# A change to a kernel

A Trainium2 kernel in Tile for eight cores. Each change is traced through the code before it is run; then its result is given, and at the end why.

## The inputs

From the reference program:

~~~python
D_MODEL = 1024
BATCH = 1
SEQ = 1024
DEPTH = 1
CHUNK = 64
HEAD_DIM = 64
N_HEADS_SB = 8
N_HEADS_FOX = 8
D_SB = N_HEADS_SB * HEAD_DIM
D_FOX = N_HEADS_FOX * HEAD_DIM
D_FF = 4 * D_MODEL
Q_BLOCK = 128
N_IN = 3 * D_SB + 3 * D_FOX + N_HEADS_FOX
N_MOD = 6
EPS = 1e-6
kernel_name = "hybrid_stickbreak_forgetting_adaln_block"
_drawn_inputs = setup_float32
def setup_float32(seed: int = 0) -> dict:
    key = jax.random.key(0)
    ks = jax.random.split(key, 20)
    f32 = jnp.float32
    nrm = lambda k, shape, s: (jax.random.normal(k, shape, f32) * s)
    D = D_MODEL
    return {
        "x": nrm(ks[0], (BATCH, SEQ, D), 1.0),
        "c": nrm(ks[1], (BATCH, D), 1.0),
        "w_ada": nrm(ks[2], (DEPTH, D, N_MOD * D), 0.2 * D ** -0.5),
        "b_ada": nrm(ks[3], (DEPTH, N_MOD * D), 0.02),
        "g_mix": 1.0 + nrm(ks[4], (DEPTH, D), 0.02),
        "w_in": nrm(ks[5], (DEPTH, D, N_IN), D ** -0.5),
        "b_f": 3.0 + nrm(ks[6], (DEPTH, N_HEADS_FOX), 0.5),
        "w_gate": nrm(ks[7], (DEPTH, D, 2 * D), D ** -0.5),
        "b_gate": nrm(ks[8], (DEPTH, 2 * D), 0.02),
        "w_out_sb": nrm(ks[9], (DEPTH, D_SB, D), D_SB ** -0.5),
        "w_out_fox": nrm(ks[10], (DEPTH, D_FOX, D), D_FOX ** -0.5),
        "w_o": nrm(ks[11], (DEPTH, D, D), D ** -0.5),
        "g_mlp": 1.0 + nrm(ks[12], (DEPTH, D), 0.02),
        "w_ff1": nrm(ks[13], (DEPTH, D, D_FF), D ** -0.5),
        "b_ff1": nrm(ks[14], (DEPTH, D_FF), 0.02),
        "w_ff2": nrm(ks[15], (DEPTH, D_FF, D), D_FF ** -0.5),
        "b_ff2": nrm(ks[16], (DEPTH, D), 0.02),
        "g_final": 1.0 + nrm(ks[17], (D,), 0.02),
    }
def setup_float32(seed=0):
    import zlib
    import numpy as np
    out = dict(_drawn_inputs(seed))
    spreads = {}
    factors = {'g_mix': 8.0,
     'b_f': 5.929,
     'b_gate': 21.994,
     'g_mlp': 8.0,
     'b_ff1': 8.0,
     'b_ff2': 200.0,
     'g_final': 24.266}
    for name, (base, spread) in spreads.items():
        noise = np.random.default_rng([zlib.crc32(name.encode()), seed]).standard_normal(out[name].shape)
        drawn = base * np.exp(spread * noise) if base else spread * noise
        out[name] = __import__('jax').numpy.asarray(drawn.astype(out[name].dtype))
    for name, factor in factors.items():
        out[name] = (out[name] * factor).astype(out[name].dtype)
    return out
def setup_inputs():
    return {k: jnp.asarray(v).astype(jnp.bfloat16) for k, v in setup_float32(0).items()}
~~~

## The kernel

This version passes the check below.

~~~python
import concourse.bass as bass
from concourse import mybir
ALL = ("core_a", "core_b", "hbm")
BF = mybir.dt.bfloat16
F32 = mybir.dt.float32
HF = mybir.dt.float16
ACT = mybir.ActivationFunctionType
OP = mybir.AluOpType
AX = mybir.AxisListType
NEG = -1.0e30
EPS = 1e-6
ASC = 64.0
def input_shard_spec():
    return {
        "x": (None, ALL, None),
        "c": (None, ALL),
        "w_ada": (None, ALL, None),
        "b_f": (None, ALL),
    }
def kernel(tc, ins, outs):
    from contextlib import ExitStack
    nc = tc.nc
    rg = [list(range(8))]
    pid = nc.sync.partition_id()
    V, S, G, T = nc.vector, nc.scalar, nc.gpsimd, nc.tensor
    nosync = mybir.DependencyInfo(mybir.DependencyClass.NoSync, mybir.DependencyReason.DATA)
    sync = mybir.DependencyInfo(mybir.DependencyClass.Sync, mybir.DependencyReason.DATA)
    def after(later, earlier):
        for a in later:
            for b in earlier:
                tc.add_manual_dep(a.ins, b.ins.name, nosync, reason="order")
    ctx = ExitStack()
    with ctx:
        cst = ctx.enter_context(tc.sbuf_pool(name="cst", bufs=1))
        wk = ctx.enter_context(tc.sbuf_pool(name="wk", bufs=3))
        wp = ctx.enter_context(tc.sbuf_pool(name="wp", bufs=20))
        ps = ctx.enter_context(tc.psum_pool(name="ps", bufs=8))
        def psb(dt=F32, name="pt"):
            return ps.tile([128, 512 if dt == F32 else 1024], dt, name=name, tag="ps")
        def gather(out, in_):
            with tc.collective(replica_groups=rg, shared_outs=[out], sems=1) as cc:
                inc = cc.remote_dma_broadcast_einops(out, in_, remote_sem=cc.sems[0], repeat="R p f -> S p R f")
                cc.wait_inc(cc.sems[0], inc, acquire=[out])
        xs = cst.tile([128, 1024], BF, name="xs")
        wada = cst.tile([128, 6144], BF, name="wada", tag="B12")
        cvec = cst.tile([128, 1], BF, name="cvec")
        vrA = cst.tile([56, 128], BF, name="vrA")
        vrB = cst.tile([128, 128], BF, name="vrB")
        V.memset(vrB[:], 0.0)
        def vrow(t, r, nm, n, eng):
            return eng.dma_start(out=t[r:r + n, :], in_=ins[nm][0].rearrange("(a p) -> a p", p=128))
        warm = cst.tile([128, 1], F32, name="warm")
        V.memset(warm[:], 0.0)
        S.activation(warm[:], warm[:], ACT.Softplus)
        nc.sync.dma_start(out=xs[:], in_=ins["x"][0])
        nc.sync.dma_start(out=cvec[:], in_=ins["c"].rearrange("a p -> p a"))
        nc.sync.dma_start(out=wada[:, 0:1024], in_=ins["w_ada"][0, :, 0:1024])
        nc.sync.dma_start(out=wada[:, 1024:2048], in_=ins["w_ada"][0, :, 1024:2048])
        vrow(vrA, 0, "g_mix", 8, nc.sync)
        vrow(vrA, 8, "b_ada", 48, nc.sync)
        win = cst.tile([128, 8, 385], BF, name="win", tag="C6")
        wsrc = ins["w_in"][0].rearrange("(a p) n -> p a n", p=128)
        def win_load(slot, t):
            if slot == 6:
                return nc.sync.dma_start(out=win[:, :, 384:385], in_=wsrc[:, :, bass.ds(pid + 3072, 1)])
            return nc.sync.dma_start(out=win[:, :, slot * 64:slot * 64 + 64], in_=wsrc[:, :, bass.ds(pid * 64 + t * 512, 64)])
        win_load(4, 2)
        win_load(5, 5)
        win_load(6, 0)
        def tri(name, dt, fill, pattern, cm, op, inv):
            t = cst.tile([128, 128], dt, name=name)
            V.memset(t[:], inv)
            G.affine_select(out=t[:], in_=t[:], pattern=[[pattern, 128]], compare_op=op, fill=fill, base=0, channel_multiplier=cm)
            return t
        ident = tri("ident", BF, 1.0, 1, -1, OP.not_equal, 0.0)
        identh = cst.tile([128, 128], HF, name="identh")
        V.tensor_copy(identh[:], ident[:])
        identf = cst.tile([128, 128], F32, name="identf")
        V.tensor_copy(identf[:], ident[:])
        mhalf = cst.tile([128, 1], F32, name="mhalf")
        V.memset(mhalf[:], -0.5)
        triS = tri("triS", BF, 0.0, -1, 1, OP.is_gt, -1.0)
        triC = tri("triC", BF, 0.0, 1, -1, OP.is_ge, -1.0)
        cumF = tri("cumF", F32, 0.0, 1, -1, OP.is_ge, 1.0)
        mk_qk = tri("mk_qk", BF, NEG, -1, 1, OP.is_ge, 0.0)
        mk_kq = tri("mk_kq", BF, NEG, 1, -1, OP.is_ge, 0.0)
        zer = cst.tile([128, 512], HF, name="zer")
        V.memset(zer[:], 0.0)
        def keep_warm(n):
            p = psb()
            for _ in range(n):
                T.matmul(p[:], identh[:], zer[:], start=True, stop=True)
        vp = psb(BF)
        T.transpose(vp[:, 0:56], vrA[:], ident[0:56, 0:56])
        vcA = cst.tile([128, 56], F32, name="vcA")
        V.tensor_copy(vcA[:], vp[:, 0:56])
        gmixc = vcA[:, 0:8]
        V.tensor_scalar(vcA[:, 16:24], vcA[:, 16:24], 1.0, None, OP.add)
        V.tensor_scalar(vcA[:, 40:48], vcA[:, 40:48], 1.0, None, OP.add)
        V.tensor_scalar(vcA[:, 8:56], vcA[:, 8:56], 0.125, None, OP.mult)
        badac = vcA[:, 8:56]
        parts = {}
        def ada(lo, hi, nm):
            n = hi - lo
            p = psb()
            for t in range(lo, hi):
                T.matmul(p[:, t - lo:t - lo + 1], wada[:, t * 128:t * 128 + 128], cvec[:], start=True, stop=True)
            part = cst.tile([128, n], F32, name="adp" + nm)
            parts[nm] = V.tensor_tensor(part[:], p[:, 0:n], badac[:, lo:hi], OP.add)
            gat = cst.tile([128, 8, n], F32, name="adg" + nm)
            gather(gat[:], part[:])
            res = cst.tile([128, n], F32, name="adr" + nm)
            V.tensor_reduce(res[:], gat[:].rearrange("p r c -> p c r"), AX.X, OP.add)
            return res
        sq = wk.tile([128, 1024], F32, name="sq", tag="big", bufs=2)
        ssx = cst.tile([128, 1], F32, name="ssx")
        S.activation(sq[:], xs[:], ACT.Square, accum_out=ssx[:])
        mod1 = ada(0, 16, "a")
        B1 = mod1[:, 0:8]
        A1 = cst.tile([128, 8], F32, name="A1")
        V.tensor_tensor(A1[:], mod1[:, 8:16], gmixc, OP.mult)
        win_d = [win_load(*a) for a in ((0, 0), (1, 3), (2, 1), (3, 4))]
        def rstd_of(ssq, name):
            r = cst.tile([128, 1], F32, name=name)
            V.tensor_scalar(r[:], ssq, 1.0 / 1024, EPS, OP.mult, OP.add)
            G.tensor_tensor(r[:], r[:], mhalf[:], OP.pow)
            return r
        rx = rstd_of(ssx[:], "rx")
        xn = cst.tile([128, 1024], HF, name="xn", tag="D2")
        V.tensor_scalar(xn[:], xs[:], rx[:], None, OP.mult)
        hall = [cst.tile([128, 8, 4, 128], HF, name=f"hall{g}", tag=f"A8{g}") for g in range(2)]
        hown = [cst.tile([128, 4, 128], HF, name=f"hown{g}") for g in range(2)]
        for q in range(4):
            hp = psb(HF)
            for j in range(2):
                kk = q * 2 + j
                T.transpose(hp[:, j * 128:j * 128 + 128], xn[:, kk * 128:kk * 128 + 128], identh[:])
            for j in range(2):
                kk = q * 2 + j
                if q % 2:
                    last_h = S.activation(hown[kk // 4][:, kk % 4, :], hp[:, j * 128:j * 128 + 128], ACT.Identity, scale=A1[:, kk:kk + 1], bias=B1[:, kk:kk + 1])
                else:
                    last_hv = V.tensor_scalar(hown[kk // 4][:, kk % 4, :], hp[:, j * 128:j * 128 + 128], A1[:, kk:kk + 1], B1[:, kk:kk + 1], OP.mult, OP.add)
        for a in win_d[:2]:
            tc.add_manual_dep(a.ins, parts["a"].ins.name, sync, reason="gate")
        for a in win_d[2:]:
            tc.add_manual_dep(a.ins, last_h.ins.name, sync, reason="gate")
        keep_warm(16)
        with tc.collective(replica_groups=rg, shared_outs=[hall[0][:], hall[1][:]], sems=2) as cc:
            incs = []
            for g in range(2):
                incs.append(cc.remote_dma_broadcast_einops(hall[g][:].rearrange("p r k f -> p r (k f)"), hown[g][:].rearrange("p k f -> p (k f)"),
                                                           remote_sem=cc.sems[g], repeat="R p f -> S p R f"))
            for g in range(2):
                cc.wait_inc(cc.sems[g], incs[g], acquire=[hall[g][:]])
        def hx(k):
            return hall[k // 4][:, :, k % 4, :]
        gt1 = cst.tile([1, 1], HF, name="gt1")
        gate_h = V.tensor_copy(gt1[:], hall[1][0:1, 0, 0, 0:1])
        def gated(d, g):
            tc.add_manual_dep(d.ins, g.ins.name, sync, reason="gate")
            return d
        chain = []
        def load(dst, src, g=None):
            d = gated(nc.sync.dma_start(out=dst, in_=src), g or gate_h)
            if len(chain) >= 3:
                gated(d, chain[-3])
            chain.append(d)
            return d
        def stream(shape, srcs, name, g=None):
            t = wp.tile(shape, BF, name=name, tag="w")
            for dst, src in srcs(t):
                load(dst, src, g)
            return t
        def kcols(nm, k0, nk, c0, ncol, g=None):
            src = ins[nm][0].rearrange("(a p) n -> p a n", p=128)[:, k0:k0 + nk, c0:c0 + ncol]
            return stream([128, nk, ncol], lambda t: [(t[:], src)], f"{nm}_{k0}_{c0}", g)
        for r, nm, n in ((0, "b_gate", 16), (16, "g_mlp", 8), (24, "b_ff1", 32)):
            gated(vrow(vrB, r, nm, n, nc.sync), gate_h)
        bfb = cst.tile([128, 1], BF, name="bfb")
        load(bfb[:], ins["b_f"][0:1, :].to_broadcast([128, 1]))
        wg = [kcols("w_gate", 0, 8, i * 256, 256) for i in range(8)]
        load(wada[:, 2048:6144], ins["w_ada"][0, :, 2048:6144])
        wout = []
        for i in range(4):
            cs = slice(i * 256, i * 256 + 256)
            wout.append(stream([128, 8, 256], lambda t: [
                (t[0:64], ins["w_out_sb"][0].rearrange("(r d) n -> d r n", d=64)[:, :, cs]),
                (t[64:128], ins["w_out_fox"][0].rearrange("(r d) n -> d r n", d=64)[:, :, cs])], f"wout{i}"))
        wo = [kcols("w_o", 0, 8, i * 256, 256) for i in range(4)]
        b2b = cst.tile([128, 1024], BF, name="b2b")
        load(b2b[:], ins["b_ff2"][0:1, :].to_broadcast([128, 1024]))
        gfb = cst.tile([128, 1024], BF, name="gfb")
        load(gfb[:], ins["g_final"][:].unsqueeze(0).to_broadcast([128, 1024]))
        w1 = [kcols("w_ff1", 0, 8, i * 256, 256) for i in range(2)]
        ms = []
        ones = cst.tile([128, 128], BF, name="ones")
        ms.append(V.memset(ones[:], 1.0))
        onesh = cst.tile([128, 128], HF, name="onesh")
        ms.append(V.memset(onesh[:], 1.0))
        onesf = cst.tile([128, 128], F32, name="onesf")
        ms.append(V.memset(onesf[:], 1.0))
        qs = cst.tile([128, 1024], HF, name="qs", tag="E2")
        KS = cst.tile([128, 1024], HF, name="KS", tag="H2")
        qf = cst.tile([128, 1024], HF, name="qf", tag="F2")
        kf = cst.tile([128, 1024], HF, name="kf", tag="G2")
        ms.append(V.memset(qf[96:128, :], 0.0))
        ms.append(V.memset(KS[64:128, :], 0.0))
        ms.append(V.memset(qf[64:96, :], ASC))
        ms.append(V.memset(kf[64:96, :], 0.0))
        ms.append(V.memset(kf[96:128, :], ASC))
        vf = cst.tile([128, 8, 65], HF, name="vf")
        ms.append(V.memset(vf[:], 1.0))
        zero8 = cst.tile([128, 8], F32, name="zero8")
        ms.append(V.memset(zero8[:], 0.0))
        after(ms, [last_hv])
        pv = [psb() for _ in range(3)]
        pq = [psb() for _ in range(2)]
        pk = [psb() for _ in range(2)]
        vs = cst.tile([128, 8, 64], HF, name="vs")
        fraw = cst.tile([128, 8], F32, name="fraw")
        bff = cst.tile([128, 1], F32, name="bff")
        ge = cst.tile([128, 8], F32, name="ge")
        def proj_v(g):
            for i in range(8):
                for k in range(g * 4, g * 4 + 4):
                    T.matmul(pv[i // 3][:, (i % 3) * 129:(i % 3) * 129 + 129], hx(k)[:, i, :], win[:, k, 256:385],
                             start=(k == 0 and i % 3 == 0), stop=(k == 7), skip_group_check=True)
        def proj_qk(g, w):
            for h in range(2):
                for k in range(g * 4, g * 4 + 4):
                    T.matmul((pq, pk)[w][h][:], win[:, k, w * 128:w * 128 + 128], hx(k)[:, h * 4:h * 4 + 4, :], start=(k == 0), stop=(k == 7))
        proj_v(0)
        proj_qk(0, 0)
        proj_v(1)
        V.tensor_copy(bff[:], bfb[:])
        ph_sig, ph_sp, ph_exp = [], [], []
        pvv = [pv[b][:, 0:(3, 3, 2)[b] * 129].rearrange("p (j d) -> p j d", d=129) for b in range(3)]
        pvs = [slice(b * 3, min(b * 3 + 3, 8)) for b in range(3)]
        for b in range(3):
            V.tensor_scalar(fraw[:, pvs[b]], pvv[b][:, :, 128], bff[:], -1.0, OP.add, OP.mult)
        ph_sp.append(S.activation(ge[:], fraw[:], ACT.Softplus))
        for b in range(3):
            S.copy(vs[:, pvs[b], :], pvv[b][:, :, 0:64])
            S.copy(vf[:, pvs[b], 0:64], pvv[b][:, :, 64:128])
        gi = cst.tile([128, 8], F32, name="gi")
        V.tensor_tensor_scan(gi[:], ge[:], zero8[:], 0.0, OP.add, OP.add)
        V.tensor_tensor(gi[:], gi[:], ge[:], OP.subtract)
        proj_qk(1, 0)
        p = psb()
        T.matmul(p[:, 0:8], cumF[:], ge[:], start=True, stop=False)
        T.matmul(p[:, 0:8], onesf[:], gi[:], start=False, stop=True)
        def split3(src, n, nm):
            sp = cst.tile([128, n, 3], HF, name=nm)
            ra = cst.tile([128, n], F32, name=nm + "a")
            rb = cst.tile([128, n], F32, name=nm + "b")
            V.tensor_copy(sp[:, :, 0], src)
            V.tensor_tensor(ra[:], src, sp[:, :, 0], OP.subtract)
            V.tensor_copy(sp[:, :, 1], ra[:])
            V.tensor_tensor(rb[:], ra[:], sp[:, :, 1], OP.subtract)
            V.tensor_copy(sp[:, :, 2], rb[:])
            return sp
        nF = cst.tile([128, 8], F32, name="nF")
        V.tensor_scalar(nF[:], p[:, 0:8], 1.0 / ASC, None, OP.mult)
        fsp = split3(nF[:], 8, "fsp")
        for h in range(2):
            sl = slice(h * 512, h * 512 + 512)
            V.tensor_scalar(qs[:, sl], pq[h][:, :], 0.125, None, OP.mult)
            V.tensor_scalar(qf[0:64, sl], pq[h][64:128, :], 0.125, None, OP.mult)
        proj_qk(0, 1)
        for h in range(2):
            p = psb()
            for j in range(4):
                T.matmul(p[0:3, j * 128:j * 128 + 128], fsp[:, h * 4 + j, :], identh[:], start=True, stop=True)
            S.copy(kf[64:67, h * 512:h * 512 + 512], p[0:3, :])
        proj_qk(1, 1)
        S.copy(KS[0:64, 0:512], pk[0][0:64, :])
        V.tensor_copy(KS[0:64, 512:1024], pk[1][0:64, :])
        S.copy(kf[0:64, 0:512], pk[0][64:128, :])
        V.tensor_copy(kf[0:64, 512:1024], pk[1][64:128, :])
        tg = cst.tile([128, 16, 128], HF, name="tg")
        def gate(g, ph):
            p = psb()
            for j in range(4):
                n = g * 4 + j
                js = slice(j * 128, j * 128 + 128)
                for k in range(8):
                    T.matmul(p[:, js], wg[n // 2][:, k, (n % 2) * 128:(n % 2) * 128 + 128], hown[k // 4][:, k % 4, :], start=(k == 0), stop=False)
                T.matmul(p[:, js], vrB[:], ident[:, n:n + 1].to_broadcast([128, 128]), start=False, stop=True)
                if j % 2 or j == 3:
                    yield
            ph.append(S.activation(tg[:, g * 4:g * 4 + 4, :].rearrange("p a b -> p (a b)"), p[:], ACT.Sigmoid))
        g0 = gate(0, ph_sig)
        for _ in range(2):
            next(g0)
        off, tot = [], 0
        for i in range(8):
            off.append(tot)
            tot += (8 - i) * 128
        beta = cst.tile([128, tot], HF, name="beta", tag="BT")
        Lt = cst.tile([128, tot], BF, name="Lt", tag="LT")
        def sb_prep(dst, func, ph):
            for h in (1, 0):
                for i in range(4 * h + 3, -1, -1):
                    q0 = max(i, 4 * h) * 128
                    q1 = (4 * h + 4) * 128
                    n = q1 - q0
                    z = psb()
                    T.matmul(z[:, 0:n], KS[:, i * 128:i * 128 + 128], qs[:, q0:q1], start=True, stop=True)
                    o = off[i] + q0 - i * 128
                    ph.append(S.activation(dst[:, o:o + n], z[:, 0:n], func))
                    if i >= 4 * h:
                        G.affine_select(out=dst[:, o:o + 128], in_=dst[:, o:o + 128], pattern=[[1, 128]], compare_op=OP.is_gt, fill=0.0, base=0, channel_multiplier=-1)
                    yield
        ocat = cst.tile([128, 8, 128], HF, name="ocat", tag="I2")
        nm = cst.tile([128, 8], F32, name="nm")
        nm2 = cst.tile([128, 8, 2], F32, name="nm2")
        def fox_max():
            for jb in range(7, -1, -1):
                c, j = jb // 4, jb % 4
                for h in range(c + 1):
                    n = 512 if h < c else (j + 1) * 128
                    p = psb()
                    T.matmul(p[:, 0:n], qf[:, jb * 128:jb * 128 + 128], kf[:, h * 512:h * 512 + n], start=True, stop=(h < c))
                    if h == c:
                        T.matmul(p[:, j * 128:j * 128 + 128], ident[:], mk_qk[:], start=False, stop=True)
                    V.tensor_reduce(nm2[:, jb, h:h + 1], p[:, 0:n], AX.X, OP.max)
                    yield
        def fox_m():
            V.tensor_copy(nm[:, 0:4], nm2[:, 0:4, 0])
            V.tensor_tensor(nm[:, 4:8], nm2[:, 4:8, 0], nm2[:, 4:8, 1], OP.max)
            V.tensor_scalar(nm[:], nm[:], -1.0 / ASC, None, OP.mult)
            msp = split3(nm[:], 8, "msp")
            yield
            yield
            yield
            yield
            for c in range(2):
                p = psb()
                for j in range(4):
                    T.matmul(p[0:3, j * 128:j * 128 + 128], msp[:, c * 4 + j, :], identh[:], start=True, stop=True)
                V.tensor_copy(qf[96:99, c * 512:c * 512 + 512], p[0:3, :])
                yield
        def fox_s(c, i):
            q0 = max(i, 4 * c) * 128
            q1 = (4 * c + 4) * 128
            n = q1 - q0
            diag = i >= 4 * c
            p = psb()
            T.matmul(p[:, 0:n], kf[:, i * 128:i * 128 + 128], qf[:, q0:q1], start=True, stop=not diag)
            if diag:
                T.matmul(p[:, 0:128], ident[:], mk_kq[:], start=False, stop=True)
            w = wk.tile([128, 512], HF, name="pf", tag="pf", bufs=4)
            ph_exp.append(S.activation(w[:, 0:n], p[:, 0:n], ACT.Exp))
            return w
        def fox_av(c, i, O, w):
            q0 = max(i, 4 * c) * 128
            n = (4 * c + 4) * 128 - q0
            for j in range(n // 128):
                jb = q0 // 128 + j
                T.matmul(O[:, (jb - 4 * c) * 65:(jb - 4 * c) * 65 + 65], w[:, j * 128:j * 128 + 128], vf[:, i, :],
                         start=(i == 4 * c + 3), stop=(i == 0), skip_group_check=True)
        def fox_done(c, O):
            rs = cst.tile([128, 4], F32, name=f"rs{c}")
            Ov = O[:, 0:260].rearrange("p (j d) -> p j d", d=65)
            V.reciprocal(rs[:], Ov[:, :, 64])
            V.tensor_tensor(ocat[:, 4 * c:4 * c + 4, 64:128], Ov[:, :, 0:64], rs[:].unsqueeze(2).to_broadcast([128, 4, 64]), OP.mult)
        def sb_geo(c, i):
            q0 = max(i, 2 * c) * 128
            n = (2 * c + 2) * 128 - q0
            return q0 // 128, n, 256 - n, off[i] + q0 - i * 128
        def sb_p(c, i, P):
            jb, n, a, o = sb_geo(c, i)
            if i < 2 * c + 1:
                _, n1, a1, o1 = sb_geo(c, i + 1)
                T.matmul(P[:, a1:256], triC[:], Lt[:, o1:o1 + n1], start=False, stop=False, skip_group_check=True)
            T.matmul(P[:, a:256], triS[:], Lt[:, o:o + n], start=(i == 2 * c + 1), stop=False, skip_group_check=True)
            w = wk.tile([128, 256], HF, name="ws", tag="ws", bufs=8)
            ph_exp.append(S.activation(w[:, 0:n], P[:, a:256], ACT.Exp))
            V.tensor_tensor(w[:, 0:n], w[:, 0:n], beta[:, o:o + n], OP.mult)
            return w
        def sb_av(c, i, O, w):
            jb, n, a, o = sb_geo(c, i)
            for j in range(n // 128):
                T.matmul(O[:, (jb + j) * 64:(jb + j) * 64 + 64], w[:, j * 128:j * 128 + 128], vs[:, i, :],
                         start=False, stop=False, skip_group_check=True)
        def run(*gens):
            gens = list(gens)
            while gens:
                for g in list(gens):
                    if next(g, gens) is gens:
                        gens.remove(g)
        from itertools import chain as seq
        run(sb_prep(Lt, ACT.Softplus, ph_sp), fox_max())
        next(g0, None)
        run(sb_prep(beta, ACT.Sigmoid, ph_sig), fox_m(), gate(1, ph_sig))
        Os = psb()
        T.matmul(Os[:], identh[:], zer[:], start=True, stop=False, skip_group_check=True)
        P = [psb() for _ in range(4)]
        Of = {}
        fx = [(0, i) for i in range(3, -1, -1)] + [(1, i) for i in range(7, -1, -1)]
        todo = [[(c, i) for i in range(2 * c + 1, -1, -1)] for c in range(4)]
        mod2 = ada(16, 48, "b")
        vpb = psb(BF)
        T.transpose(vpb[:, 0:56], vrB[0:56, :], ident[0:56, 0:56])
        vcB = cst.tile([128, 56], F32, name="vcB")
        V.tensor_copy(vcB[:], vpb[:, 0:56])
        gmlpc, b1c = vcB[:, 16:24], vcB[:, 24:56]
        B2, GT2 = mod2[:, 8:16], mod2[:, 24:32]
        GT1 = mod2[:, 0:8]
        A2 = cst.tile([128, 8], F32, name="A2")
        V.tensor_tensor(A2[:], mod2[:, 16:24], gmlpc, OP.mult)
        xTp = psb(BF)
        for k in range(8):
            T.transpose(xTp[:, k * 128:k * 128 + 128], xs[:, k * 128:k * 128 + 128], ident[:])
        GA = cst.tile([128, 8], F32, name="GA")
        V.tensor_tensor(GA[:], GT1, A2[:], OP.mult)
        xT = cst.tile([128, 8, 128], BF, name="xT")
        V.tensor_copy(xT[:].rearrange("p a b -> p (a b)"), xTp[:])
        xTA = cst.tile([128, 8, 128], HF, name="xTA")
        for n in range(8):
            G.tensor_scalar(xTA[:, n, :], xT[:, n, :], A2[:, n:n + 1], None, OP.mult)
        osend = cst.tile([128, 8, 128], HF, name="osend", tag="D2")
        def to_send(g):
            otp = psb(HF)
            for j in range(4):
                T.transpose(otp[:, j * 128:j * 128 + 128], ocat[:, g * 4 + j, :], identh[:])
            V.tensor_copy(osend[:, g * 4:g * 4 + 4, :].rearrange("p a b -> p (a b)"), otp[:, 0:512])
        pend = []
        for rnd in range(9):
            new = []
            for c in (3, 2, 1, 0):
                if todo[c]:
                    i = todo[c].pop(0)[1]
                    new.append((sb_av, (c, i, Os, sb_p(c, i, P[c]))))
            for _ in range((1, 1, 1, 1, 2, 2, 2, 2, 0)[rnd]):
                c, i = fx.pop(0)
                if c not in Of:
                    Of[c] = psb()
                new.append((fox_av, (c, i, Of[c], fox_s(c, i))))
            for f, a in pend:
                f(*a)
                if f is fox_av and a[1] == 0:
                    fox_done(a[0], a[2])
            pend = new
            if rnd == 5:
                V.tensor_copy(ocat[:, 0:4, 0:64], Os[:, 0:256].rearrange("p (j d) -> p j d", d=64))
            if rnd == 7:
                to_send(0)
        V.tensor_copy(ocat[:, 4:8, 0:64], Os[:, 256:512].rearrange("p (j d) -> p j d", d=64))
        to_send(1)
        after(ph_sig, ph_sp)
        after(ph_exp, ph_sig)
        orecv = cst.tile([128, 8, 128], HF, name="orecv", tag="E2")
        with tc.collective(replica_groups=rg, shared_outs=[orecv[:]], sems=1) as cc:
            inc = cc.remote_dma_broadcast_einops(orecv[:], osend[:], remote_sem=cc.sems[0], rearrange="R p S f -> S p R f")
            cc.wait_inc(cc.sems[0], inc, acquire=[orecv[:]])
        go = V.tensor_copy(gt1[:], orecv[0:1, 0, 0:1])
        w1 += [kcols("w_ff1", 0, 8, i * 256, 256, go) for i in range(2, 16)]
        w2 = [[kcols("w_ff2", f * 4, 4, h * 512, 512, go) for f in range(8)] for h in range(2)]
        ph_s2 = []
        for g in (gate(2, ph_s2), gate(3, ph_s2)):
            for _ in g:
                pass
        sqw = S.activation(warm[:], warm[:], ACT.Sqrt)
        after(ph_s2, ph_exp)
        after([sqw], ph_s2)
        mT = cst.tile([128, 8, 128], HF, name="mT", tag="F2")
        x2T = cst.tile([128, 8, 128], F32, name="x2T", tag="C6")
        sqT = cst.tile([128, 8, 128], BF, name="sqT", tag="H2")
        x2A = cst.tile([128, 8, 129], HF, name="x2A", tag="G2")
        pw = [psb(), psb()]
        def wo_mm(k, n):
            T.matmul(pw[n // 4][:, (n % 4) * 128:(n % 4) * 128 + 128], wo[n // 2][:, k, (n % 2) * 128:(n % 2) * 128 + 128], mT[:, k, :],
                     start=(k == 0 and n % 4 == 0), stop=(k == 7), skip_group_check=True)
        for g in range(4):
            pa, pb = psb(), psb()
            for j in range(2):
                js = slice(j * 128, j * 128 + 128)
                for r in range(8):
                    T.matmul(pa[:, js], wout[g][0:64, r, js], orecv[0:64, r, :], start=(r == 0), stop=(r == 7))
                    T.matmul(pb[:, js], wout[g][64:128, r, js], orecv[64:128, r, :], start=(r == 0), stop=(r == 7))
            m1 = wk.tile([128, 256], F32, name="m1", tag="m1", bufs=2)
            m2 = wk.tile([128, 256], F32, name="m2", tag="m2", bufs=2)
            gs = slice(g * 2, g * 2 + 2)
            V.tensor_tensor(m1[:], tg[:, gs, :].rearrange("p a b -> p (a b)"), pa[:, 0:256], OP.mult)
            V.tensor_tensor(m2[:], tg[:, 8 + g * 2:10 + g * 2, :].rearrange("p a b -> p (a b)"), pb[:, 0:256], OP.mult)
            V.tensor_tensor(mT[:, gs, :].rearrange("p a b -> p (a b)"), m1[:], m2[:], OP.add)
        for k in range(6):
            for n in range(8):
                wo_mm(k, n)
        for n in range(8):
            wo_mm(6, n)
            wo_mm(7, n)
        for n in range(8):
            V.scalar_tensor_tensor(x2A[:, n, 0:128], pw[n // 4][:, (n % 4) * 128:(n % 4) * 128 + 128], GA[:, n:n + 1], xTA[:, n, :], OP.mult, OP.add)
        V.tensor_copy(x2A[:, :, 128], B2)
        for n in range(8):
            V.scalar_tensor_tensor(x2T[:, n, :], pw[n // 4][:, (n % 4) * 128:(n % 4) * 128 + 128], GT1[:, n:n + 1], xT[:, n, :], OP.mult, OP.add)
            if n % 4 == 3:
                S.activation(sqT[:, n - 3:n + 1, :], x2T[:, n - 3:n + 1, :], ACT.Square)
        r2 = cst.tile([128, 128], F32, name="r2")
        def rms2():
            sp2 = psb()
            for k in range(8):
                T.matmul(sp2[:, 0:128], ones[:], sqT[:, k, :], start=(k == 0), stop=(k == 7))
            epst = cst.tile([128, 1], F32, name="epst")
            G.memset(epst[:], EPS)
            S.activation(r2[:], sp2[:, 0:128], ACT.Sqrt, bias=epst[:], scale=1.0 / 1024)
            V.reciprocal(r2[:], r2[:])
        uT = cst.tile([128, 32, 128], BF, name="uT", tag="B12")
        t2 = cst.tile([128, 1024], F32, name="t2", tag="LT")
        for g in range(11):
            fs = list(range(g * 3, min(g * 3 + 3, 32)))
            nf = len(fs)
            p = psb()
            for j, f in enumerate(fs):
                for k in range(8):
                    T.matmul(p[:, j * 129:j * 129 + 129], w1[f // 2][:, k, (f % 2) * 128:(f % 2) * 128 + 128], x2A[:, k, :], start=(k == 0), stop=(k == 7))
            if g == 0:
                rms2()
            pv3 = p[:, 0:nf * 129].rearrange("p (j d) -> p j d", d=129)
            cb = wk.tile([128, 3], F32, name="cb", tag="cb")
            V.tensor_tensor(cb[:, 0:nf], pv3[:, :, 128], b1c[:, fs[0]:fs[0] + nf], OP.add)
            ur = wk.tile([128, 3, 128], F32, name="ur", tag="ur", bufs=2)
            V.tensor_tensor(ur[:, 0:nf, :], pv3[:, :, 0:128], r2[:].unsqueeze(1).to_broadcast([128, nf, 128]), OP.mult)
            uh = wk.tile([128, 3, 128], HF, name="uh", tag="uh", bufs=2)
            for j in range(nf):
                S.activation(uh[:, j, :], ur[:, j, :], ACT.Relu, bias=cb[:, j:j + 1])
            V.tensor_tensor(uT[:, fs[0]:fs[0] + nf, :], uh[:, 0:nf, :], uh[:, 0:nf, :], OP.mult)
            if g in (5, 7):
                h = (g - 5) // 2
                sl = slice(h * 512, h * 512 + 512)
                p = psb()
                for k in range(4):
                    T.transpose(p[:, k * 128:k * 128 + 128], x2T[:, h * 4 + k, :], identf[:])
                V.tensor_tensor(t2[:, sl], t2[:, sl], p[:], OP.add)
            if g == 3:
                gt2b = cst.tile([128, 1024], F32, name="gt2b")
                for h in range(2):
                    dg = wk.tile([128, 4, 128], HF, name="dg", tag="big", bufs=2)
                    for k in range(4):
                        G.tensor_scalar(dg[:, k, :], identh[:], GT2[:, h * 4 + k:h * 4 + k + 1], None, OP.mult)
                    p = psb()
                    T.matmul(p[:], onesh[:], dg[:].rearrange("p a b -> p (a b)"), start=True, stop=True)
                    V.tensor_copy(gt2b[:, h * 512:h * 512 + 512], p[:])
                G.tensor_tensor(t2[:], gt2b[:], b2b[:], OP.mult)
        x3 = cst.tile([128, 1024], F32, name="x3", tag="BT")
        ss3 = cst.tile([128, 2], F32, name="ss3")
        for h in range(2):
            y = psb()
            for f in range(32):
                T.matmul(y[:], uT[:, f, :], w2[h][f // 4][:, f % 4, :], start=(f == 0), stop=(f == 31))
            sl = slice(h * 512, h * 512 + 512)
            V.tensor_tensor(x3[:, sl], y[:], gt2b[:, sl], OP.mult)
            V.tensor_tensor(x3[:, sl], x3[:, sl], t2[:, sl], OP.add)
            sq3 = wk.tile([128, 512], F32, name="sq3", tag="big", bufs=2)
            S.activation(sq3[:], x3[:, sl], ACT.Square, accum_out=ss3[:, h:h + 1])
        ss = cst.tile([128, 1], F32, name="ss")
        V.tensor_tensor(ss[:], ss3[:, 0:1], ss3[:, 1:2], OP.add)
        r3 = rstd_of(ss[:], "r3")
        fin = cst.tile([128, 1024], BF, name="fin", tag="I2")
        V.scalar_tensor_tensor(fin[:], x3[:], r3[:], gfb[:], OP.mult, OP.mult)
        for h in range(2):
            fall = cst.tile([128, 8, 512], BF, name=f"fall{h}", tag=f"A8{h}")
            gather(fall[:], fin[:, h * 512:h * 512 + 512])
            nc.sync.dma_start(out=outs[0][0].rearrange("(r p) f -> p r f", p=128)[:, :, h * 512:h * 512 + 512], in_=fall[:])
~~~

## The check

Each version is built for the chip and then run in the instruction-level simulator with its race detector on. The run must end, and the outputs must be finite and agree with the reference within bounds. A version can fail by a data race, a semaphore race, a deadlock, NaN or inf, wrong values, a read of memory that it has not written, or a refusal by the build. The simulator fills memory that was never written with NaN and refuses most reads of bytes that still belong to an earlier tile. Tile gives a tile its slot at its first write; tiles of one tag take their slots in the order in which the code first writes them, while other ready work may be reordered; a deadlock over slots is found when the kernel is built. The race detector takes semaphore waits and drains, with what follows from them, as order. Queue order serves between TensorE's matmuls and transposes, except in the row-tile case below; on another engine it does not order a compute instruction's write after an earlier compute instruction's read, whatever the distance. It also counts as data races, when nothing orders them, two engines on one PSUM bank and 32-partition quadrant, reads included; two matmuls from different row tiles of one tiling mode into one bank and quadrant; and two Pool instructions in which different Q7 cores both read or both write the same 16 partitions, the cores being counted from each operand's start partition. A wait on an engine's compute instruction covers its earlier compute instructions. Most reads of SBUF or PSUM bytes last written under another tensor's name are refused, padding included.

## Change 1, to the kernel above

~~~diff
--- before.py
+++ after.py
@@ -1,5 +1,6 @@
 import concourse.bass as bass
 from concourse import mybir
+from concourse.libnrt import PhysicalAddress, get_dma_mask_from_physical, logical_to_physical_core_id
 ALL = ("core_a", "core_b", "hbm")
 BF = mybir.dt.bfloat16
 F32 = mybir.dt.float32
@@ -161,16 +162,18 @@
             tc.add_manual_dep(d.ins, g.ins.name, sync, reason="gate")
             return d
         chain = []
-        def load(dst, src, g=None):
+        def load(dst, src, g=None, last=True):
             d = gated(nc.sync.dma_start(out=dst, in_=src), g or gate_h)
             if len(chain) >= 3:
                 gated(d, chain[-3])
-            chain.append(d)
+            if last:
+                chain.append(d)
             return d
         def stream(shape, srcs, name, g=None):
             t = wp.tile(shape, BF, name=name, tag="w")
-            for dst, src in srcs(t):
-                load(dst, src, g)
+            pieces = srcs(t)
+            for i, (dst, src) in enumerate(pieces):
+                load(dst, src, g, i == len(pieces) - 1)
             return t
         def kcols(nm, k0, nk, c0, ncol, g=None):
             src = ins[nm][0].rearrange("(a p) n -> p a n", p=128)[:, k0:k0 + nk, c0:c0 + ncol]
@@ -192,7 +195,7 @@
         load(b2b[:], ins["b_ff2"][0:1, :].to_broadcast([128, 1024]))
         gfb = cst.tile([128, 1024], BF, name="gfb")
         load(gfb[:], ins["g_final"][:].unsqueeze(0).to_broadcast([128, 1024]))
-        w1 = [kcols("w_ff1", 0, 8, i * 256, 256) for i in range(2)]
+        w1 = [kcols("w_ff1", 0, 8, i * 256, 256) for i in range(4)]
         ms = []
         ones = cst.tile([128, 128], BF, name="ones")
         ms.append(V.memset(ones[:], 1.0))
@@ -456,7 +459,7 @@
             inc = cc.remote_dma_broadcast_einops(orecv[:], osend[:], remote_sem=cc.sems[0], rearrange="R p S f -> S p R f")
             cc.wait_inc(cc.sems[0], inc, acquire=[orecv[:]])
         go = V.tensor_copy(gt1[:], orecv[0:1, 0, 0:1])
-        w1 += [kcols("w_ff1", 0, 8, i * 256, 256, go) for i in range(2, 16)]
+        w1 += [kcols("w_ff1", 0, 8, i * 256, 256, go) for i in range(4, 16)]
         w2 = [[kcols("w_ff2", f * 4, 4, h * 512, 512, go) for f in range(8)] for h in range(2)]
         ph_s2 = []
         for g in (gate(2, ph_s2), gate(3, ph_s2)):
@@ -546,22 +549,49 @@
                     V.tensor_copy(gt2b[:, h * 512:h * 512 + 512], p[:])
                 G.tensor_tensor(t2[:], gt2b[:], b2b[:], OP.mult)
         x3 = cst.tile([128, 1024], F32, name="x3", tag="BT")
-        ss3 = cst.tile([128, 2], F32, name="ss3")
-        for h in range(2):
+        ss3 = cst.tile([128, 3], F32, name="ss3")
+        xg = cst.tile([128, 1024], F32, name="xg", tag="I4")
+        srt = cst.tile([128, 1], F32, name="srt")
+        for i, (c0, c1) in enumerate(((0, 512), (512, 768), (768, 1024))):
             y = psb()
+            n, h = c1 - c0, c0 // 512
             for f in range(32):
-                T.matmul(y[:], uT[:, f, :], w2[h][f // 4][:, f % 4, :], start=(f == 0), stop=(f == 31))
-            sl = slice(h * 512, h * 512 + 512)
-            V.tensor_tensor(x3[:, sl], y[:], gt2b[:, sl], OP.mult)
+                T.matmul(y[:, 0:n], uT[:, f, :], w2[h][f // 4][:, f % 4, c0 - 512 * h:c1 - 512 * h], start=(f == 0), stop=(f == 31))
+            sl = slice(c0, c1)
+            V.tensor_tensor(x3[:, sl], y[:, 0:n], gt2b[:, sl], OP.mult)
             V.tensor_tensor(x3[:, sl], x3[:, sl], t2[:, sl], OP.add)
             sq3 = wk.tile([128, 512], F32, name="sq3", tag="big", bufs=2)
-            S.activation(sq3[:], x3[:, sl], ACT.Square, accum_out=ss3[:, h:h + 1])
-        ss = cst.tile([128, 1], F32, name="ss")
-        V.tensor_tensor(ss[:], ss3[:, 0:1], ss3[:, 1:2], OP.add)
-        r3 = rstd_of(ss[:], "r3")
-        fin = cst.tile([128, 1024], BF, name="fin", tag="I2")
-        V.scalar_tensor_tensor(fin[:], x3[:], r3[:], gfb[:], OP.mult, OP.mult)
+            S.activation(sq3[:, 0:n], x3[:, sl], ACT.Square, accum_out=ss3[:, i:i + 1])
+            (G if i < 2 else V).tensor_tensor(xg[:, sl], x3[:, sl], gfb[:, sl], OP.mult)
+            if i == 1:
+                V.tensor_tensor(srt[:], ss3[:, 0:1], ss3[:, 1:2], OP.add)
+                V.tensor_scalar(srt[:], srt[:], 1.0 / 1024, EPS, OP.mult, OP.add)
+        r3 = cst.tile([128, 1], F32, name="r3")
+        S.activation(r3[:], ss3[:, 2:3], ACT.Sqrt, bias=srt[:], scale=1.0 / 1024)
+        V.reciprocal(r3[:], r3[:])
+        fin = [cst.tile([128, 512], BF, name=f"fin{h}") for h in range(2)]
+        V.tensor_scalar(fin[0][:], xg[:, 0:512], r3[:], None, OP.mult)
+        S.activation(fin[1][:], xg[:, 512:1024], ACT.Copy, scale=r3[:])
+        fall = [cst.tile([128, 8, 512], BF, name=f"fall{h}", tag=f"A8{h}") for h in range(2)]
+        phys_of = [[logical_to_physical_core_id(lg, node, trn_type="TRN2") for lg in range(128)] for node in range(4)]
+        narms = 128 if phys_of[0] == phys_of[1] else 512
+        with tc.collective(replica_groups=rg, shared_outs=[fall[0][:], fall[1][:]], sems=2) as cc:
+            for arm in tc.SwitchCoreId([mybir.EngineType.Pool], n=narms):
+                phys = phys_of[arm.node_id_4]
+                rank = arm.logical % 8
+                first = arm.logical - rank
+                root = phys[first]
+                if rank:
+                    pa = PhysicalAddress.from_phys(root, node_id=arm.node_id_4)
+                    for h in range(2):
+                        cc.remote_dma(fall[h][:, rank, :], fin[h][:], remote_sem=cc.sems[h], pid=pa.pnc, routing_id=pa.rid,
+                                      dma_engine_mask=get_dma_mask_from_physical(phys[arm.logical], root))
+                else:
+                    cc.wait_entry_barrier(synchronizes=[fall[0][:], fall[1][:]])
+                    inc = sum(bin(get_dma_mask_from_physical(phys[first + r], root)).count("1") for r in range(1, 8))
+                    for h in range(2):
+                        cc.wait_inc(cc.sems[h], inc, acquire=[fall[h][:]])
         for h in range(2):
-            fall = cst.tile([128, 8, 512], BF, name=f"fall{h}", tag=f"A8{h}")
-            gather(fall[:], fin[:, h * 512:h * 512 + 512])
-            nc.sync.dma_start(out=outs[0][0].rearrange("(r p) f -> p r f", p=128)[:, :, h * 512:h * 512 + 512], in_=fall[:])
+            ov = outs[0][0].rearrange("(r p) f -> p r f", p=128)[:, :, h * 512:h * 512 + 512]
+            nc.scalar.dma_start(out=ov[:, 0, :], in_=fin[h][:])
+            nc.sync.dma_start(out=ov[:, 1:8, :], in_=fall[h][:, 1:8, :])
~~~

### Trace

1. The hunks, in diff order.
 - Import of `PhysicalAddress`, `get_dma_mask_from_physical`, `logical_to_physical_core_id`.
 - `load(..., last=True)` appends to `chain` only for a tile's last piece. `stream` passes `last` per piece. Only `wout` has two pieces.
 - `w1` loads four tiles before the `go` gate and twelve after it. Pool `wp`, tag `w`, 20 slots.
 - The tail has three column pieces, `ss3` of three columns, new `xg` (tag I4), `srt`, `r3` by ScalarE Sqrt, and two `fin` tiles.
 - The final exchange becomes sends from ranks 1 to 7 to rank 0, with two semaphores and `fall` on tags A80 and A81.
 - The output goes out as one DMA from `fin[h]` and one from `fall[h][:, 1:8, :]`, per half.

2. Does the `chain` edit drop a needed wait? The edges added through `chain[-3]` only pace the loads. Each `wout` piece still gets `gated(d, g or gate_h)`, and both pieces write disjoint partitions, 0:64 and 64:128. The matmuls' data dependencies on each piece are traced by Tile from the tile accesses. An unchained first piece is therefore still awaited by its readers, so the question closes.

3. Can the slots of tag `w` deadlock? First writes run in the order `wg` 8, `wout` 4, `wo` 4, `w1` 4, which makes exactly 20. The old count was 18. Each tile is 8·256·2 = 4096 bytes, and a `w2` tile is 4·512·2 = 4096 bytes.
 - `w1[4]` takes the slot of `wg[0]`, whose readers are gate 0's matmuls.
 - `w1[8]` takes that of `wg[4]`, read in gate 2, which needs no later weight.
 - `w1[12..15]` take the `wout` slots, and `w2[0][0..3]` the `wo` slots. The first four `w1` tiles are then replaced, and finally `w1[4..11]`.
 - Every release depends on matmuls using earlier tiles only, and the last `w2` tiles wait on feed-forward groups before the `y` loop. No cycle forms.

4. The arithmetic of the tail. Trips are (0,512), (512,768) and (768,1024), with n = 512, 256, 256 and h = 0, 1, 1.
 - The `w2` columns are 0:512, 0:256 and 256:512. One matmul output is at most 512 fp32, one bank, and each `y` is a new PSUM tile.
 - `ss3[:, i]` is written on each trip. At i = 1 `srt` becomes (s0+s1)/1024 + EPS. The Sqrt then computes sqrt(s2/1024 + srt), and the reciprocal gives the same rstd as before.
 - `xg` is x3·gfb over all 1024 columns before either `fin` reads it. The Pool operands `x3`, `gfb` and `xg` are in SBUF and start at partition 0, so each Q7 core keeps its own 16 partitions.
 The values agree.

5. Are the new operands legal? `S.activation(fin[1][:], ..., ACT.Copy, scale=r3[:])` uses a [128,1] fp32 scale. The Trainium skill, ScalarE page, gives ACTIVATE scale and bias as immediates or per-partition pointers. The tables page notes special operand handling for Copy without excluding a pointer scale. Sqrt with `bias=srt[:]` has the same form as the kernel's own `epst`. No refusal follows from these lines.

6. Space. `xg` adds 4096 bytes a partition and the two `fin` tiles 2048. The `fin` that used tag I2 goes, but `ocat` keeps that slot. Growth is about 6 KiB. A complete total would also need pool padding and the collective's storage, so none is formed here.

7. Who sends and who waits? Under `SwitchCoreId`, `rank = arm.logical % 8`. For rank 3, `root` is the physical id of rank 0, and two `remote_dma` calls write `fall[h][:, 3, :]` there from `fin[h]`. On rank 0 the arm takes the entry barrier and waits for `inc`, the popcount of the masks for r = 1..7, on each `cc.sems[h]`. The two halves use separate semaphores, so increments of one cannot fill the other's count. Whether `remote_dma` itself awaits the root's readiness lies inside the builder. The lines do not show a race.

8. Which bytes does root's store read? `fall[h][:, 1:8, :]` covers slots 1 to 7, all filled by senders and acquired by `wait_inc(..., acquire=[fall[h][:]])`. Slot 0 comes from `fin[h]` through `nc.scalar.dma_start`, and the two stores write disjoint rows `ov[:, 0, :]` and `ov[:, 1:8, :]`. Root is sound.

9. Which bytes does rank 3's store read? The final loop stands outside the switch, so `nc.sync.dma_start(out=ov[:, 1:8, :], in_=fall[h][:, 1:8, :])` runs on all eight cores. On rank 3 the writers of its own `fall` would have to be sends aimed at it. Every send uses `pid=pa.pnc, routing_id=pa.rid` built from `root`, hence rank 0 only. No local instruction writes `fall` either. The old `gather` broadcast to every core and acquired `out` everywhere, and that went with the removed lines.

10. What lies in those bytes? `fall0` and `fall1` carry tags A80 and A81, the slots of `hall[0]` and `hall[1]`. A `hall` tile has 8·4·128·2 = 8192 bytes a partition, and `fall` has 8·512·2 = 8192, the same extent. Ranks 1 to 7 thus read 7168 bytes a partition last written as `hall`'s fp16 data. Does `shared_outs` make them written? It names the destination; the only printed `acquire` of `fall` is in the rank 0 arm. Nothing printed renews the bytes on the other ranks.

11. Weighing. The weight slots, tail arithmetic and root's own path close. Step 9's read occurs on seven cores on every schedule, of bytes still belonging to `hall`, and would be refused before any output comparison. The remaining doubt is whether the simulator applies its ownership check to those cores' collective buffers. The forecast is a refused read of another tile's data.

Verdict before the run: it reads memory that it has not written, or goes out of bounds (chance of passing: 36 in 100).

### Result

The version read memory that it had not written, or went out of bounds.

~~~text
concourse.bass_interp.WorkerFailure: Worker process crashed during simulation: 5 (exit code 1), 6 (exit code 1)
Worker 5 raised RuntimeError: Attempt to read data for sbuf tensor fall0_1965 (id: 221) accessed memory that's potentially conflicting with
- hall0_207 (line 132, id: 32)
(The other workers' errors are in this exception's `raised`, and on stderr.)
~~~

## Why change 1 failed

Another version passed the same check. Against the failing version:

~~~diff
--- before.py
+++ after.py
@@ -548,6 +548,9 @@
                     T.matmul(p[:], onesh[:], dg[:].rearrange("p a b -> p (a b)"), start=True, stop=True)
                     V.tensor_copy(gt2b[:, h * 512:h * 512 + 512], p[:])
                 G.tensor_tensor(t2[:], gt2b[:], b2b[:], OP.mult)
+        fall = [cst.tile([128, 8, 512], BF, name=f"fall{h}", tag=f"A8{h}") for h in range(2)]
+        for h in range(2):
+            G.memset(fall[h][:], 0.0)
         x3 = cst.tile([128, 1024], F32, name="x3", tag="BT")
         ss3 = cst.tile([128, 3], F32, name="ss3")
         xg = cst.tile([128, 1024], F32, name="xg", tag="I4")
@@ -572,7 +575,6 @@
         fin = [cst.tile([128, 512], BF, name=f"fin{h}") for h in range(2)]
         V.tensor_scalar(fin[0][:], xg[:, 0:512], r3[:], None, OP.mult)
         S.activation(fin[1][:], xg[:, 512:1024], ACT.Copy, scale=r3[:])
-        fall = [cst.tile([128, 8, 512], BF, name=f"fall{h}", tag=f"A8{h}") for h in range(2)]
         phys_of = [[logical_to_physical_core_id(lg, node, trn_type="TRN2") for lg in range(128)] for node in range(4)]
         narms = 128 if phys_of[0] == phys_of[1] else 512
         with tc.collective(replica_groups=rg, shared_outs=[fall[0][:], fall[1][:]], sems=2) as cc:
~~~

The store `nc.sync.dma_start(out=ov[:, 1:8, :], in_=fall[h][:, 1:8, :])` stands outside the core switch, so every core runs it. The sends that fill `fall` are all addressed to `root`, through `pid=pa.pnc, routing_id=pa.rid`. On ranks 1 to 7 nothing writes the local `fall`. Its tag `A8{h}` reuses the slot of `hall{h}`, whose fp16 data was the last content. Worker 5 therefore read `fall0` over bytes belonging to `hall0`, the pair the message names; workers 5 and 6 are printed as crashed.

The deciding rule is the checker's: most reads of bytes last written under another tensor's name are refused, and this store's is one of them. In the kernel before the change `gather` broadcast into every core's `fall` and acquired it there.

The repair moves the `fall` tiles up and adds `G.memset(fall[h][:], 0.0)`, so each core writes its tile before the store. That removes the refusal, but ranks 1 to 7 then store zeros in row blocks 1 to 7: it makes the read defined and does not deliver the gathered result to those cores.

On a chip the read itself would not fault by anything printed; those cores' outputs would carry stale `hall` data in seven row blocks. Whether their output copies count is not printed, so harm to the final result is unclear.

The trace in hindsight. Steps 9 and 10 decided it: every send goes to rank 0, the store runs on all cores, and the slot is that of `hall`. Their counts hold: a `hall` tile is 8·4·128·2 = 8192 bytes, `fall` 8·512·2 = 8192, and seven slots of 1024 bytes give 7168.

One point of step 7 is false: the rank 0 arm does not itself wait for `inc`. `cc.wait_inc` only declares the count, and what waits for it is the later store that reads the acquired `fall[h]`. The forecast does not rest on that point. In step 3, 8+4+4+4 = 20 tiles and 4096 bytes each are right. Step 7 left the sender's readiness to the builder and step 5 found no refusal of Copy with a pointer scale; the version that passed keeps those lines unchanged, so the check accepts both. The result settles step 11's doubt: the ownership check does apply to these buffers.

To carry over. When a broadcast is replaced by sends to one core, check every later read of the destination tile that still runs on all cores, and find who writes those bytes on each non-receiving core.
